# A change to a kernel

A Trainium2 kernel in raw Bass. Each change is traced through the code before it is run; then its result is given, and at the end why.

## The inputs

From the reference program:

~~~python
D_MODEL = 1024
BATCH = 1
SEQ = 128
DEPTH = 2
DEC_BATCH = 1
DEC_SEQ = 256
PAST_LEN = 128
GRID_W = 64
N_EVEN = (DEPTH + 1) // 2
N_ODD = DEPTH // 2
D_A = D_MODEL // 2
D_B = D_MODEL - D_A
A_HEADS = 4
A_DK = D_A // A_HEADS
A_DV = D_A // A_HEADS
B_HEADS = 8
B_DH = D_B // B_HEADS
NA_ROWS = 8
NA_COLS = 16
CHUNK = 32
Q_BLOCK = 128
CONV_W = 3
D_FF = ((8 * D_MODEL // 3 + 127) // 128) * 128
N_MOD = 9
AB_IN = 5 * D_A + 3 * D_B
EPS = 1e-6
LB_MAX = 1.0 - 1e-4
kernel_name = "hybrid_hgrn2_natten_shortconv_diffusion_step"
_drawn_inputs = setup_inputs
def setup_inputs(seed: int = 0) -> dict:
    key = jax.random.key(seed)
    ks = jax.random.split(key, 24)
    D = D_MODEL
    def nrm(k, shape, s):
        return jax.random.normal(k, shape, jnp.float32) * s
    return {
        'x_prompt': nrm(ks[0], (BATCH, SEQ, D), 1.0),
        'x_sample': nrm(ks[1], (DEC_BATCH, DEC_SEQ, D), 1.0),
        'c': nrm(ks[2], (DEC_BATCH, D), 1.0),
        'state_hgrn': nrm(ks[3], (DEC_BATCH, N_EVEN, 2, A_HEADS, A_DK, A_DV), 0.5),
        'cache_k': nrm(ks[4], (DEC_BATCH, N_EVEN, B_HEADS, PAST_LEN, B_DH), 1.0),
        'cache_v': nrm(ks[5], (DEC_BATCH, N_EVEN, B_HEADS, PAST_LEN, B_DH), 1.0),
        'c_ctx': nrm(ks[6], (D,), 1.0),
        'mod_w': nrm(ks[7], (DEPTH, D, N_MOD * D), D ** -0.5),
        'mod_b': nrm(ks[8], (DEPTH, N_MOD * D), 0.02),
        'norm_pre': 1.0 + nrm(ks[9], (DEPTH, 3, D), 0.02),
        'norm_post': 1.0 + nrm(ks[10], (DEPTH, 3, D), 0.02),
        'ffn_w_in': nrm(ks[11], (DEPTH, 2, D, 2 * D_FF), D ** -0.5),
        'ffn_w_out': nrm(ks[12], (DEPTH, 2, D_FF, D), D_FF ** -0.5),
        'ab_w_in': nrm(ks[13], (N_EVEN, D, AB_IN), D ** -0.5),
        'ab_w_out': nrm(ks[14], (N_EVEN, D_A + D_B, D), (D_A + D_B) ** -0.5),
        'a_lb': nrm(ks[15], (N_EVEN, 2, D_A), 1.0),
        'a_gnorm': 1.0 + nrm(ks[16], (N_EVEN, A_DV), 0.02),
        'b_rpb': nrm(ks[17], (N_EVEN, B_HEADS, 2 * NA_ROWS - 1, 2 * NA_COLS - 1), 0.1),
        'cv_w_in': nrm(ks[18], (N_ODD, D, 3 * D), D ** -0.5),
        'cv_conv': nrm(ks[19], (N_ODD, CONV_W, D), CONV_W ** -0.5),
        'cv_w_out': nrm(ks[20], (N_ODD, D, D), D ** -0.5),
    }
def setup_inputs(seed=0):
    import zlib
    import numpy as np
    out = dict(_drawn_inputs(seed))
    spreads = {}
    factors = {'norm_post': 2.95, 'a_gnorm': 4.979, 'b_rpb': 5.025}
    for name, (base, spread) in spreads.items():
        noise = np.random.default_rng([zlib.crc32(name.encode()), seed]).standard_normal(out[name].shape)
        drawn = base * np.exp(spread * noise) if base else spread * noise
        out[name] = __import__('jax').numpy.asarray(drawn.astype(out[name].dtype))
    for name, factor in factors.items():
        out[name] = (out[name] * factor).astype(out[name].dtype)
    return out
~~~

## The kernel

This version passes the check below. Parts that the changes do not touch are left out, as marked.

~~~python
from contextlib import ExitStack
import numpy as np
import concourse.bass as bass
from concourse import mybir
P = 128
D_MODEL, SEQ, DEC_SEQ, DEPTH = 1024, 128, 256, 2
NT = SEQ + DEC_SEQ
GROUPS = ((0, SEQ), (SEQ, NT))
KD = D_MODEL // P
D_FF = 2816
KF = D_FF // P
D_A = D_MODEL // 2
# ... lines 13 to 16 left out
TOKS = NT // P
UNITS = HEADS_A * TOKS
EPS = 1e-6
LB_MAX = 1.0 - 1e-4
# ... lines 21 to 26 stand in the diff
I32 = mybir.dt.int32
ALU = mybir.AluOpType
# ... lines 29 to 32 left out
SUBLAYERS = (("ffn", 0), ("even", 0), ("ffn", 1), ("ffn", 2), ("odd", 0), ("ffn", 3))
HALF = (0.5, 1.0, 0.5, 0.5, 1.0, 0.5)
BETWEEN = ("modB", "modD", "modE", "modH", "modJ")
MOD_GROUPS = {"mod0": 2, "modA": 1, "modK": 1, "modL": 1, "modB": 1, "modC": 6, "modD": 1, "modE": 1, "modG": 1,
              "modH": 1, "modI": 1, "modJ": 1}
def first_group(st):
    names = list(MOD_GROUPS)
    return sum(MOD_GROUPS[n] for n in names[:names.index(st)])
OPEN_BANK = (7, 6, 4, 7)
MOD_BANK = [7, 6, 7, 3, 2, 6, 5, 2, 3, 2, 3, 2, 6, 6, 7, 6, 0, 6]
# ... lines 43 to 46 left out
def constants():
# ... lines 48 to 57 left out
    order = np.concatenate([np.arange(64)[::-1], 64 + np.arange(64)[::-1]])
    return np.eye(P, dtype=np.float32), masks, window[order]
def ring_order():
    def run(st, a, b):
        return [(st, n) for n in range(a, b)]
    order = run("mod0", 0, 2) + run("in0", 0, 2) + run("mod0", 2, 8) + run("in0", 2, 22)
    order += run("modA", 0, 4) + run("out0", 0, 5) + run("modK", 0, 4) + run("out0", 5, 9) + run("modL", 0, 4)
    order += run("out0", 9, 12)
    for s in range(1, 6):
        kind, middle = SUBLAYERS[s][0], {3: ("modG", 4), 4: ("modI", 4)}
        order += run(f"in{s}", 0, 2) + run(BETWEEN[s - 1], 0, 4)
        if kind == "even":
            order += run(f"in{s}", 2, 6) + run("modC", 0, 2) + run(f"in{s}", 6, 7) + run("modC", 2, 4)
            order += run(f"in{s}", 7, 9) + run("modC", 4, 8) + run(f"in{s}", 9, 10)
            for q in range(4):
                order += run("modC", 8 + 4 * q, 12 + 4 * q) + run(f"in{s}", 10 + q, 11 + q)
            order += run(f"in{s}", 14, 16)
        else:
            order += run(f"in{s}", 2, IN_SLOTS[kind])
# ... lines 77 to 87 stand in the diff
            freed.append(("mod", mod))
        else:
            split += 1
            freed.append(("split", split))
    for st in stages:
        stages[st]["n"] = sum(1 for at in place if at[0] == st)
    return stages, freed, place
def trunk(nc, x_prompt, x_sample, c, state_hgrn, cache_k, cache_v, c_ctx, mod_w, mod_b, norm_pre, norm_post,
# ... lines 96 to 98 left out
    stages, freed, place = plan()
    ctx = ExitStack()
    with ctx:
        def sb(name, shape, dt=F32):
            return ctx.enter_context(nc.sbuf_tensor(name, shape, dt))
        def sem(name):
            return ctx.enter_context(nc.semaphore(name))
        X = sb("X", [P, KD, NT])
        RAW = sb("RAW", [P, RING, 8, 256])
        WH = sb("WH", [P, 4, 8, P], F32R)
        WL = sb("WL", [P, 4, 8, P], F32R)
        TT = sb("TT", [P, 4, NT])
        SQ = sb("SQ", [P, 2, NT])
        with nc.sbuf_tensor("BELOW_KPL", [P, 512], F32):
            with nc.sbuf_tensor("KPL", [P, 4, P], F32R) as KPL:
                pass
        SUMS = sb("SUMS", [P, 3 * NT])
        ACC, ROOT, RSTD = (SUMS[:, i * NT:(i + 1) * NT] for i in range(3))
        IDENT = sb("IDENT", [P, P])
        ONES = sb("ONES", [P, P])
# ... lines 119 to 122 left out
        ROWS = sb("ROWS", [P, 256])
        MOD = sb("MOD", [P, 144, 2])
        CA = sb("CA", [P, 6, KD, 2])
        CC = sb("CC", [P, 6, KD, 2])
# ... lines 127 to 133 stand in the diff
        HH = sb("HH", [P, KD, NT], F32R)
        HL = sb("HL", [P, KD, NT], F32R)
        MIX_WORDS = 17152
        with nc.sbuf_tensor("AH", [P, KF, NT], F32R) as AH:
            with nc.sbuf_tensor("AL", [P, KF, NT], F32R) as AL:
                pass
        with ExitStack() as over_mix:
            def under(name, *shape):
                return over_mix.enter_context(nc.sbuf_tensor(name, [P, *shape], F32R))
            BQH, BKH = under("BQH", 4, NT), under("BKH", 4, NT)
            under("BELOW_KPH", 4 * NT + 384)
# ... lines 145 to 150 stand in the diff
            v = MIX[:, at:at + n]
            if len(shape) == 2:
# ... lines 153 to 165 left out
        QF, KFW, FF, FB, KBW, V, G = (mix(AT0 + i * W15, 4, NT) for i in range(7))
# ... lines 167 to 170 left out
        ST = mix(3 * W15 + 384, 8, P)
# ... lines 172 to 176 left out
        CB, CG = mix(0, KD, PADDED), mix(KD * PADDED, KD, PADDED)
        U = mix(2 * KD * PADDED, 2, PADDED)
# ... lines 179 to 183 left out
        bank = [ctx.enter_context(nc.psum_tensor(f"bank{i}", [P, 512], F32)) for i in range(8)]
# ... lines 185 to 189 left out
        half_ready = sem("half_ready")
        half_used = sem("half_used")
# ... lines 192 to 194 left out
        mod_cols = sem("mod_cols")
# ... lines 196 to 208 left out
        stat_done = sem("stat_done")
# ... lines 210 to 216 left out
        h_ready = sem("h_ready")
# ... lines 218 to 222 left out
        out_done = sem("out_done")
        out_sqy = sem("out_sqy")
        sq_added = sem("sq_added")
        y_added = sem("y_added")
        xy_done = sem("xy_done")
        xy_added = sem("xy_added")
# ... lines 229 to 237 left out
        cat_hi, cat_ready = sem("cat_hi"), sem("cat_ready")
# ... lines 239 to 246 left out
        pads_set, conv_step, conv_done = sem("pads_set"), sem("conv_step"), sem("conv_done")
# ... lines 248 to 266 left out
                return cols(ab_w_out[0], n * 256), 8
            return cols((cv_w_in if st.startswith("in") else cv_w_out)[0], n * 256), 8
# ... lines 269 to 284 stand in the diff
        def split_dve(e, st, jj, nk, i=0):
            out = []
            p, _ = ring_at(st, jj)
# ... lines 288 to 297 stand in the diff
            kind = SUBLAYERS[int(st[-1])][0]
            return min(8, KF - 8 * (n % 3)) if kind == "ffn" and st.startswith("out") else 8
        def ahead(e, split, s, part, n):
            st, n2 = f"{part}{s}", n + 2
            if n2 >= stages[st]["n"]:
                if part == "out" and s == 5 or part == "in" and SUBLAYERS[s][0] == "even":
                    return [lambda: None] * 2
                st, n2 = f"in{s + 1}" if part == "out" else f"out{s}", n2 - stages[st]["n"]
            return split(e, st, n2, out_nk(st, n2))
        def ffn_pairs(e, body, after_first):
            body(0, 0)
            after_first()
            with e.Fori(0, 3) as i:
# ... lines 311 to 356 stand in the diff
            return bank[tau % 4 if tau < 12 else tau % 2 if tau < 24 else 4 + tau % 4]
        def two_halves(t, other, at, blocks, b, left=0, right=None):
            a, z = t.rearrange("p h n -> p (h n)"), other.rearrange("p h n -> p (h n)")
# ... lines 360 to 372 left out
        def _(sp):
            def load(st, jj, src, nk, i=0):
                p, _ = ring_at(st, jj)
# ... lines 376 to 383 left out
            for st, n in ring_order():
# ... lines 385 to 388 left out
                elif n == 8:
                    f, m = SUBLAYERS[int(st[-1])][1], stages[st]["m"]
                    w = ffn_w_in[f // 2, f % 2].rearrange("(k p) n -> p k n", p=P)
                    with sp.Fori(0, 2) as i:
                        for j in range(8, 14):
                            sp.wait_ge(half_ready, i * 12 + 2 * (m + j - RING + 1))
# ... lines 395 to 397 left out
        def _(pool):
            pool.memset(ONES[:], 1.0)
            pool.memset(COND[:], 0.0)
            pool.memset(W7[:], 1.0)
            pool.memset(EPSC[:], EPS).then_inc(const_set, 1)
            def first_splits(st):
                pool.wait_ge(half_ready, 2 * stages[st]["m"])
# ... lines 405 to 417 stand in the diff
            pool.dma_start(CV, cache_v[0, 0].rearrange("h t d -> t h d")).then_inc(ctx_landed, 16)
# ... lines 419 to 427 left out
            for h in range(HEADS_B):
# ... lines 429 to 433 left out
                pool.tensor_tensor(BIAS[h % 2], rows, WINDOW[:].rearrange("p (a b) -> p a b", a=1)
                                   .broadcast_to([P, 6, GRID_W]), ALU.add).then_inc(bias_ready, 1)
                if h < HEADS_B - 2:
                    pool.wait_ge(bias_ready, h + 1)
# ... lines 438 to 445 stand in the diff
            rows = [(PAR_MOD, mod_b.rearrange("l (t p) -> (l t) p", p=P)),
# ... lines 447 to 454 left out
            for r0, src in rows:
                done, n = 0, src.shape[0]
                while done < n:
                    tile, at = divmod(r0 + done, P)
                    k = min(n - done, P - at)
                    act.dma_start(PS[at:at + k, tile, :], src[done:done + k, :]).then_inc(setup_landed, 16)
# ... lines 461 to 472 left out
            def mod_rows_out(g):
                B = bank[MOD_BANK[g]]
# ... lines 475 to 483 left out
            def root(src, at, when):
                act.wait_ge(*when)
                act.activation(STAT[:, at, :], src, ACT.Sqrt, bias=EPSC[:, 0:1],
                               scale=1.0 / D_MODEL).then_inc(root_done, 1)
# ... lines 488 to 519 left out
            def tile_squares(s, st, n, b, d):
                act.wait_ge(half_used, used(st, n, b))
                B = bank[4 + d % 4]
# ... lines 523 to 525 left out
                act.activation(o2, cols3(B), ACT.Square).then_inc(out_sq, 1)
# ... lines 527 to 530 left out
                if d >= 3:
                    act.wait_ge(y_added, 6 * s + d - 2)
# ... lines 533 to 535 left out
            def tile_scaled(s, OUT, d):
                for g, (t0, t1) in enumerate(GROUPS):
                    a = act.activation(OUT[:, d, t0:t1], bank[4 + d % 4][:, t0:t1], ACT.Copy,
                                       scale=CC[:, s, d, g:g + 1])
                a.then_inc(out_done, 1)
            def out_tile(s, OUT, st, n, b, d):
                tile_squares(s, st, n, b, d)
# ... lines 543 to 554 stand in the diff
                if s == 5:
                    return
                root(STAT[:, 4, :], 5, (sum_step, 5 * (s + 1)))
                high_parts(s + 1, 2)
                mod_rows_out(between(s + 1))
            def ffn(s):
                f, st = SUBLAYERS[s][1], f"in{s}"
                def pair(i, j):
                    nxt = [split_act(act, st, j + 2 + q, 8, i) for q in range(2)] if j < 20 else \
                        [split_act(act, f"out{s}", q, 8) for q in range(2)]
                    base = 22 * f + j
                    for b in range(2):
                        nxt[0][b]()
                        act.wait_ge(half_used, i * 12 + used(st, j, b))
                        act.wait_ge(gated, i * 6 + (base + b + 1))
                        act.activation(TT[:, b, :], cols3(bank[b]), ACT.Silu).then_inc(silu_done, 1)
# ... lines 571 to 800 left out
        def _(dve):
# ... lines 802 to 846 left out
            def full(s, d):
                dve.wait_ge(h_scaled, 8 * s + d + 1)
                if d >= 2:
                    dve.wait_ge(h_ready, 8 * s + d - 1)
# ... lines 851 to 854 left out
            def low(s, d):
                dve.wait_ge(h_full, 8 * s + d + 1)
                dve.wait_ge(h_hi, 8 * s + d + 1)
                dve.tensor_tensor(HL[:, d, :], TT[:, 2 + d % 2, :], HH[:, d, :].bitcast(F32),
                                  ALU.subtract).then_inc(h_ready, 1)
            def add_terms(s, d, OUT):
                if d == 0 and s == 5:
                    return
                if d == 0:
# ... lines 864 to 870 stand in the diff
                dve.tensor_tensor(ACC[:], ACC[:], SQ[:, d % 2, :], ALU.add).then_inc(sq_added, 1)
# ... lines 872 to 874 left out
                dve.wait_ge(y_added, 6 * s + d - 1)
                dve.tensor_tensor(RSTD[:], RSTD[:], TT[:, 2 + d % 2, :], ALU.add).then_inc(y_added, 1)
                dve.wait_ge(out_done, 4 + 8 * s + d + 1)
                dve.wait_ge(xy_added, 6 * s + d - 1)
                dve.tensor_tensor(TT[:, 0, :], X[:, d, :], OUT[:, d, :], ALU.mult).then_inc(xy_done, 1)
                dve.wait_ge(xy_done, 8 * s + d + 1)
                dve.tensor_tensor(ROOT[:], ROOT[:], TT[:, 0, :], ALU.add).then_inc(xy_added, 1)
            def scale_y(s, OUT, d):
                dve.wait_ge(row_bcast, 2 * s + 2)
                dve.wait_ge(out_done, 4 + 8 * s + d + 1)
                dve.tensor_tensor(OUT[:, d, :], OUT[:, d, :], cols3(bank[4]), ALU.mult).then_inc(y_scaled, 1)
            def add_y(OUT, d, n):
# ... lines 887 to 895 stand in the diff
                one_over(0, 2 * s + 2)
                if s == 5:
                    scale_y(s, OUT, 0)
                    for d in range(KD):
                        if d < 7:
# ... lines 901 to 907 stand in the diff
                dve.tensor_tensor(a, sum_y2, r, ALU.mult).then_inc(sum_step, 1)
                dve.wait_ge(sum_step, 5 * s + 1)
                dve.scalar_tensor_tensor(a, sum_xy, 2.0, a, ALU.mult, ALU.add).then_inc(sum_step, 1)
                dve.wait_ge(sum_step, 5 * s + 2)
                dve.tensor_tensor(q, a, r, ALU.mult).then_inc(sum_step, 1)
# ... lines 913 to 925 left out
                for d in range(1, KD):
# ... lines 927 to 930 left out
                    low(s, d - 1)
# ... lines 932 to 938 stand in the diff
                    nxt = [split_dve(dve, st, j + 2 + q, 8, i) for q in range(2)] if j < 20 else \
                        [split_dve(dve, f"out{s}", q, 8) for q in range(2)]
# ... lines 941 to 943 left out
                    for b in range(2):
                        nxt[1][b]()
                        dve.wait_ge(silu_done, i * 6 + (2 + base + b + 1))
                        dve.wait_ge(half_used, i * 12 + used(st, j + 1, b))
                        dve.wait_ge(act_ready, i * 6 + (base + b + 1))
                        dve.tensor_tensor(TT[:, 2 + b, :], TT[:, b, :], cols3(bank[2 + b]),
                                          ALU.mult).then_inc(gated, 1)
                    for b in range(2):
                        dve.wait_ge(act_hi, i * 6 + (base + b + 1))
                        at = bass.ds(i * 6 + (j + b), 1)
                        dve.tensor_tensor(AL[:, at, :], TT[:, 2 + b:3 + b, :], AH[:, at, :].bitcast(F32),
                                          ALU.subtract).then_inc(act_ready, 1)
# ... lines 956 to 966 left out
            def even(s):
# ... lines 968 to 1120 left out
                for h in range(HEADS_A):
                    dve.wait_ge(o_root, h + 1)
                    dve.reciprocal(RSTD[:], ROOT[:]).then_inc(o_step, 1)
# ... lines 1124 to 1126 left out
                    dve.tensor_tensor(FF[:, h, :], FF[:, h, :], RSTD[:], ALU.mult).then_inc(o_step, 1)
                    dve.wait_ge(o_step, 3 * h + 2)
                    dve.scalar_tensor_tensor(FF[:, h, :], FF[:, h, :], PAR[:, PAR_GN:PAR_GN + 1], G[:, h, :],
                                             ALU.mult, ALU.mult).then_inc(o_step, 1)
                head_lo(HEADS_A - 1)
                dve.wait_ge(half_ready, 2 * stages[f"out{s}"]["m"] + 4)
                for n_ in range(3):
                    for b in range(2):
                        ahead(dve, split_dve, s, "out", n_)[b]()
                        add_terms(s, 2 * n_ + b, OUTM)
                turnover(s, OUTM, 3)
            def odd(s):
                for t in (CB, CG, U):
                    for at in (0, SEQ + 1, PADDED - 1):
                        x = dve.memset(t[:, :, at:at + 1], 0.0)
                x.then_inc(pads_set, 1)
                dve.wait_ge(pads_set, 1)
                def conv_lo(d):
                    dve.wait_ge(cat_hi, 8 + d + 1)
                    dve.wait_ge(conv_done, d + 1)
                    for g, (t0, t1) in enumerate(GROUPS):
                        x = dve.tensor_tensor(HL[:, d, t0:t1], CG[:, d, t0 + 1 + g:t1 + 1 + g],
                                              HH[:, d, t0:t1].bitcast(F32), ALU.subtract)
                    x.then_inc(cat_ready, 1)
                for tau in range(24):
                    if tau % 2 == 0:
                        for half in ahead(dve, split_dve, s, "in", tau // 2):
                            half()
                    if tau == 3:
                        coefficients(between(s))
                    if tau < 16:
                        continue
                    d = tau - 16
                    if d == 6:
                        conv_lo(0)
# ... lines 1162 to 1166 left out
                    dve.wait_ge(half_used, used(f"in{s}", tau // 2, tau % 2))
# ... lines 1168 to 1231 left out
        def _(pe):
# ... lines 1233 to 1238 left out
            def mod_pair(st, n, steps=range(KD)):
                k = 4 * first_group(st) + n
                g, q = divmod(k, 4)
                (p0, uses0), (p1, uses1) = ring_at(st, n), ring_at(st, n + 1)
                if q == 0 and steps[0] == 0:
                    for earlier in range(g - 1, -1, -1):
                        if MOD_BANK[earlier] == MOD_BANK[g]:
                            pe.wait_ge(mod_cols, earlier + 1)
                            break
                pe.wait_ge(raw_landed[p0], 16 * (uses0 + 1))
                pe.wait_ge(raw_landed[p1], 16 * (uses1 + 1))
                at = (q // 2) * P
                for kk in steps:
                    for strip in range(4):
                        half = slice((strip % 2) * P, (strip % 2) * P + P)
                        mm = pe.matmul(bank[MOD_BANK[g]][32 * strip:32 * strip + 32, at:at + P], COND[:, kk, :],
                                       RAW[:, (p0, p1)[strip // 2], kk, half], start=(kk == 0), stop=(kk == KD - 1))
                if steps[-1] == KD - 1:
                    mm.then_inc(mod_used, 2)
            def open_piece(n):
                (p0, uses0), (p1, uses1) = ring_at("mod0", 2 * n), ring_at("mod0", 2 * n + 1)
                if n == 3:
                    pe.wait_ge(open_cols, 1)
                pe.wait_ge(raw_landed[p0], 16 * (uses0 + 1))
                pe.wait_ge(raw_landed[p1], 16 * (uses1 + 1))
                for kk in range(KD):
                    for strip in range(4):
                        half = slice((strip % 2) * P, (strip % 2) * P + P)
                        mm = pe.matmul(bank[OPEN_BANK[n]][32 * strip:32 * strip + 32, 0:P], COND[:, kk, :],
                                       RAW[:, (p0, p1)[strip // 2], kk, half], start=(kk == 0), stop=(kk == KD - 1))
                mm.then_inc(mod_used, 2)
            def open_turn(n):
                pick = IDENT[:].rearrange("p (q r) -> p q r", r=32)[:, :, 0:2]
                pe.wait_ge(open_rows, n + 1)
                pe.matmul(bank[OPEN_BANK[n]][:, 0:8].rearrange("p (q g) -> p q g", g=2),
                          ROWS[:, n % 2 * P:n % 2 * P + P], pick, start=True, stop=True).then_inc(open_turned, 1)
            def mod_turn(g):
                pick = IDENT[:].rearrange("p (q r) -> p q r", r=32)[:, :, 0:2]
                B = bank[MOD_BANK[g]]
                pe.wait_ge(mod_rows, g + 1)
                for h in range(2):
                    mm = pe.matmul(B[:, 8 * h:8 * h + 8].rearrange("p (q g) -> p q g", g=2),
                                   ROWS[:, h * P:(h + 1) * P], pick, start=True, stop=True)
                mm.then_inc(mod_turned, 1)
            def mod_group(st):
                mod_pair(st, 0)
                mod_pair(st, 2)
            def sums(B, src, weights, columns, opens=False, closes=False):
                for t in range(TOKS):
                    mm = pe.matmul(B[:, columns(t)], src[:, t * P:(t + 1) * P], weights(t),
                                   start=opens and t == 0, stop=closes and t == TOKS - 1)
                return mm
            def spread(B, at):
                for t in range(TOKS):
                    mm = pe.matmul(B[:, t * P:(t + 1) * P], STAT[:, at, t:t + 1].broadcast_to([P, P]), IDENT[:],
                                   start=True, stop=True)
                mm.then_inc(row_bcast, 1)
# ... lines 1296 to 1349 stand in the diff
                    base = 22 * f + j
                    if j == 0:
# ... lines 1352 to 1363 left out
                mods_at = {0: {-1: "modA", 3: "modK", 7: "modL"}, 3: {-1: "modG"}}.get(s, {})
                def quarter_pair(i, jj):
                    for j in jj:
                        r = j % 3
                        for b in range(2):
                            t = (2 * (j // 3) + b) % 4
                            if r == 0:
                                pe.wait_ge(out_done, i * 4 + (8 * s + 2 * (j // 3) + b + 1))
                            if b == 0:
# ... lines 1373 to 1402 stand in the diff
                        pe.wait_ge(s_exp, tau - 1)
                    elif tau == 26:
# ... lines 1405 to 1411 left out
                    part = AB_ORDER[tau // 2] // 2
                    if part not in (3, 7):
# ... lines 1414 to 1422 stand in the diff
                        for kk in range(KD):
                            pe.matmul(out, HH[:, kk, tok], WH[:, k:k + 2, kk, :], start=(kk == 0), stop=False)
                            pe.matmul(out, HL[:, kk, tok], WH[:, k:k + 2, kk, :], start=False, stop=False)
                            mm = pe.matmul(out, HH[:, kk, tok], WL[:, k:k + 2, kk, :], start=False,
                                           stop=(kk == KD - 1))
                    if tau % 2:
                        mm.then_inc(half_used, 2)
# ... lines 1430 to 1432 left out
                for tau in range(4, 12):
                    proj(tau)
                    if tau == 5:
                        pe.wait_ge(ctx_landed, 32)
                        pe.wait_ge(mod_cols, between(s) + 1)
# ... lines 1438 to 1558 left out
                pe.wait_ge(mod_cols, first_group("modD"))
# ... lines 1560 to 1566 left out
                for h in range(HEADS_A):
                    pe.wait_ge(st_ready, 4 * h + 4)
                    for t in (1, 2):
                        out = bank[h][:, t * P:(t + 1) * P]
                        first = (ST[:, h, :], KFW[:, h, P:2 * P])
                        last = (ST[:, 4 + h, :], KBW[:, h, P:2 * P])
                        pe.matmul(out, first[t - 1], QF[:, h, t * P:(t + 1) * P], start=False, stop=False)
                        mm = pe.matmul(out, last[2 - t], QB[:, h, t * P:(t + 1) * P], start=False, stop=(t == 2))
# ... lines 1575 to 1583 stand in the diff
                    pass
                out_small(s)
                turnover(s)
            def odd(s):
                first_four(s)
                mod_turn(between(s))
                for tau in range(4, 24):
# ... lines 1591 to 1593 left out
                        pe.wait_ge(proj_out, 32 + tau - 3)
# ... lines 1595 to 1601 stand in the diff
                pe.wait_ge(mod_cols, first_group("modI") + 1)
                turnover(s)
            pe.sem_inc(silu_done, 2)
            pe.sem_inc(out_done, 4)
            pe.wait_ge(cond_ready, 1)
            open_piece(0)
            pe.wait_ge(x_landed, 16 * TOKS)
# ... lines 1609 to 1649 left out
~~~

## The check

Each version is built for the chip and then run in the instruction-level simulator with its race detector on. The run must end, and the outputs must be finite and agree with the reference within bounds. A version can fail by a data race, a semaphore race, a deadlock, NaN or inf, wrong values, a read of memory that it has not written, or a refusal by the build. The simulator fills memory that was never written with NaN and refuses most reads of bytes that still belong to an earlier tile.

## Change 1, to the kernel above

~~~diff
--- before.py
+++ after.py
@@ -21,6 +21,7 @@
 LEVELS = 7
 PADDED = NT + 3
 RING = 6
+SUM_COLS = 48
 NEG = -1e30
 F32 = mybir.dt.float32
 F32R = mybir.dt.float32r
@@ -77,11 +78,13 @@
         order += run(middle[s][0], 0, middle[s][1]) if s in middle else []
         order += run(f"out{s}", 0, OUT_SLOTS[kind])
     return order
+def leads(st):
+    return st.startswith("in") and st != "in0"
 def plan():
     stages, freed, place, split, mod = {}, [], {}, 0, 0
     for st, n in ring_order():
         if st not in stages:
-            stages[st] = dict(m=split, q=mod)
+            stages[st] = dict(m=split, q=mod, apart=sum(1 for other in stages if leads(other)))
         place[st, n] = len(freed)
         if st.startswith("mod"):
             mod += 1
@@ -127,7 +130,7 @@
         LBT = sb("LBT", [P, 4, 8])
         SMALL = sb("SMALL", [P, 3, 4])
         STAT = sb("STAT", [P, 8, TOKS])
-        W7 = sb("W7", [P, 2, 2])
+        W7 = sb("W7", [P, 2, 2, SUM_COLS])
         EPSC = sb("EPSC", [P, 1])
         with nc.sbuf_tensor("OUTF", [P, KD, NT], F32) as OUTF:
             pass
@@ -145,6 +148,12 @@
             KPH = under("KPH", 4, P)
             under("BELOW_BQL", 512 + 5 * 4 * NT)
             BQL, BKL = under("BQL", 4, NT), under("BKL", 4, NT)
+        LEAD_AT = {s: (1792, 2816, 3840, 4864) if s in (2, 5) else (1792, 8448, 9472, 10496) for s in range(1, 6)}
+        def lead(at):
+            with ExitStack() as over:
+                over.enter_context(nc.sbuf_tensor(f"BELOW_LEAD{at}", [P, at], F32))
+                return over.enter_context(nc.sbuf_tensor(f"LEAD{at}", [P, 8, P], F32R))
+        LEAD = {at: lead(at) for at in sorted({at for s in LEAD_AT for at in LEAD_AT[s]})}
         MIX = sb("MIX", [P, MIX_WORDS])
         def mix(at, *shape):
             n = int(np.prod(shape))
@@ -269,16 +278,30 @@
         AB_ORDER = [10, 11, 12, 13, 14, 15, 2, 3, 4, 5, 0, 1, 6, 7, 8, 9]
         def used(st, n, b):
             return 4 + 2 * (stages[st]["m"] + n) + b + 1
+        def w_high(st, h):
+            if leads(st) and h < 2:
+                return LEAD[LEAD_AT[int(st[-1])][h]]
+            return WH[:, place_of(st, h)]
+        def w_low(st, h):
+            if leads(st) and h < 2:
+                return LEAD[LEAD_AT[int(st[-1])][2 + h]]
+            return WL[:, place_of(st, h)]
+        def place_of(st, h):
+            return (2 * (stages[st]["m"] - stages[st]["apart"]) + h - 2 * leads(st)) % 4
+        def place_free(st, h):
+            at = 2 * stages[st]["m"] + h
+            if leads(st) and h < 2:
+                return at - h
+            return at - 1 if leads(st) and h < 6 else at + 1
         def split_act(e, st, jj, nk, i=0):
             yield_b = []
             p, uses = ring_at(st, jj)
-            m = stages[st]["m"] + jj
             for b in range(2):
                 def half(b=b):
                     if b == 0:
                         e.wait_ge(raw_landed[p], (i + uses + 1) * 16)
-                    e.wait_ge(half_used, i * 12 + (2 * m + b + 1))
-                    e.activation(WH[:, (2 * m + b) % 4, 0:nk, :], RAW[:, p, 0:nk, b * P:(b + 1) * P],
+                    e.wait_ge(half_used, i * 12 + place_free(st, 2 * jj + b))
+                    e.activation(w_high(st, 2 * jj + b)[:, 0:nk, :], RAW[:, p, 0:nk, b * P:(b + 1) * P],
                                  ACT.Copy).then_inc(half_hi, 1)
                 yield_b.append(half)
             return yield_b
@@ -288,10 +311,10 @@
             m = stages[st]["m"] + jj
             for b in range(2):
                 def half(b=b):
-                    k = (2 * m + b) % 4
                     e.wait_ge(half_hi, i * 12 + (2 * m + b + 1))
-                    e.tensor_tensor(WL[:, k, 0:nk, :], RAW[:, p, 0:nk, b * P:(b + 1) * P],
-                                    WH[:, k, 0:nk, :].bitcast(F32), ALU.subtract).then_inc(half_ready, 1)
+                    e.tensor_tensor(w_low(st, 2 * jj + b)[:, 0:nk, :], RAW[:, p, 0:nk, b * P:(b + 1) * P],
+                                    w_high(st, 2 * jj + b)[:, 0:nk, :].bitcast(F32),
+                                    ALU.subtract).then_inc(half_ready, 1)
                 out.append(half)
             return out
         def out_nk(st, n):
@@ -311,46 +334,47 @@
                 for j in (2, 4, 6):
                     body(i, j)
             body(0, 20)
-        def pe_half(e, st, jj, xh, xl, nk, out, first, last, i=0):
+        def pe_half(e, st, jj, xh, xl, nk, out, first, last, i=0, within=None):
             H = 2 * stages[st]["m"] + jj
             e.wait_ge(half_ready, i * 12 + (H + 1))
-            k = H % 4
+            hi, lo = w_high(st, jj), w_low(st, jj)
             for kk in range(nk):
-                e.matmul(out, WH[:, k, kk, :], xh(kk), start=(first and kk == 0), stop=False)
-                e.matmul(out, WH[:, k, kk, :], xl(kk), start=False, stop=False)
-                mm = e.matmul(out, WL[:, k, kk, :], xh(kk), start=False, stop=(last and kk == nk - 1))
+                e.matmul(out, hi[:, kk, :], xh(kk), start=(first and kk == 0), stop=False)
+                e.matmul(out, hi[:, kk, :], xl(kk), start=False, stop=False)
+                mm = e.matmul(out, lo[:, kk, :], xh(kk), start=False, stop=(last and kk == nk - 1))
+                if within and kk in within:
+                    within[kk]()
             mm.then_inc(half_used, 1)
-        def pe_four(e, st, outs, order, high_ready, ready, tail):
+        def pe_four(e, st, outs, order, high_ready, ready, by_bank):
             H = 2 * stages[st]["m"]
-            kh = [(H + b) % 4 for b in range(4)]
-            high_ready(order[0])
-            for b in range(4):
-                e.wait_ge(half_ready, H + b + 1)
-                e.matmul(outs[b], WH[:, kh[b], order[0], :], HH[:, order[0], :], start=True, stop=False)
-                e.matmul(outs[b], WL[:, kh[b], order[0], :], HH[:, order[0], :], start=False, stop=False)
-            ready(order[0])
-            for b in range(4):
-                e.matmul(outs[b], WH[:, kh[b], order[0], :], HL[:, order[0], :], start=False, stop=False)
-            yield
-            for kk in order[1:len(order) - tail]:
+            hi, lo = [w_high(st, b) for b in range(4)], [w_low(st, b) for b in range(4)]
+            for n, kk in enumerate(order):
+                last = n == len(order) - 1
+                high_ready(kk)
+                if last and by_bank:
+                    ready(kk)
+                    for b in range(4):
+                        e.matmul(outs[b], hi[b][:, kk, :], HH[:, kk, :], start=False, stop=False)
+                        e.matmul(outs[b], lo[b][:, kk, :], HH[:, kk, :], start=False, stop=False)
+                        e.matmul(outs[b], hi[b][:, kk, :], HL[:, kk, :], start=False, stop=True).then_inc(half_used, 1)
+                    yield
+                    return
+                for b in range(4):
+                    if n == 0:
+                        e.wait_ge(half_ready, H + b + 1)
+                    e.matmul(outs[b], hi[b][:, kk, :], HH[:, kk, :], start=(n == 0), stop=False)
+                    e.matmul(outs[b], lo[b][:, kk, :], HH[:, kk, :], start=False, stop=False)
+                yield
                 ready(kk)
                 for b in range(4):
-                    e.matmul(outs[b], WH[:, kh[b], kk, :], HH[:, kk, :], start=False, stop=False)
-                    e.matmul(outs[b], WH[:, kh[b], kk, :], HL[:, kk, :], start=False, stop=False)
-                    e.matmul(outs[b], WL[:, kh[b], kk, :], HH[:, kk, :], start=False, stop=False)
+                    mm = e.matmul(outs[b], hi[b][:, kk, :], HL[:, kk, :], start=False, stop=last)
+                    if last:
+                        mm.then_inc(half_used, 1)
                 yield
-            for kk in order[len(order) - tail:]:
-                ready(kk)
-            for b in range(4):
-                for kk in order[len(order) - tail:]:
-                    last = kk == order[-1]
-                    e.matmul(outs[b], WH[:, kh[b], kk, :], HH[:, kk, :], start=False, stop=False)
-                    e.matmul(outs[b], WH[:, kh[b], kk, :], HL[:, kk, :], start=False, stop=False)
-                    mm = e.matmul(outs[b], WL[:, kh[b], kk, :], HH[:, kk, :], start=False, stop=last)
-                mm.then_inc(half_used, 1)
-            yield
         def cols3(t):
             return t[:, 0:NT]
+        def sum_of(B, k):
+            return B[:, 0:6 * SUM_COLS].rearrange("p (t k n) -> p t k n", t=TOKS, k=2)[:, :, k, 0]
         hh = lambda kk: HH[:, kk, :]
         hl = lambda kk: HL[:, kk, :]
         def ab_bank(tau):
@@ -405,13 +429,9 @@
                 for n in range(2):
                     for half in split_dve(pool, st, n, 8):
                         half()
-            def half_low(st):
-                pool.wait_ge(half_ready, 2 * stages[st]["m"] + 3)
-                split_dve(pool, st, 1, 8)[1]()
             first_splits("in0")
             pool.dma_start(LMASK[:], level_masks).then_inc(masks_landed, 16)
             pool.dma_start(WINDOW[:], window_mask).then_inc(masks_landed, 16)
-            half_low("in1")
             pool.wait_ge(masks_landed, 16 * 2)
             pool.wait_ge(h_ready, 16)
             pool.dma_start(CKR, cache_k[0, 0].rearrange("h t d -> t h d")).then_inc(ctx_landed, 16)
@@ -438,8 +458,6 @@
                     bias_load(h + 2)
             pool.wait_ge(pv_done, 24)
             pool.dma_start(ST, state_hgrn[0, 0].rearrange("w h k v -> k (w h) v")).then_inc(state_landed, 16)
-            for s in range(2, 6):
-                half_low(f"in{s}")
         @block.scalar
         def _(act):
             act.dma_start(IDENT[:], identity).then_inc(setup_landed, 16)
@@ -543,12 +561,12 @@
                 tile_scaled(s, OUT, d)
             def turnover(s, OUT, n):
                 st = f"out{s}"
-                nxt = ahead(act, split_act, s, "out", n)
+                if s < 5:
+                    for half in split_act(act, f"in{s + 1}", 1, 8):
+                        half()
                 out_tile(s, OUT, st, n, 0, 6)
-                nxt[0]()
                 tile_squares(s, st, n, 1, 7)
-                nxt[1]()
-                root(bank[0][:, 0:6].rearrange("p (t k) -> p k t", k=2)[:, 0, :], 0, (stat_done, 2 * s + 1))
+                root(sum_of(bank[0], 0), 0, (stat_done, 2 * s + 1))
                 if s < 5:
                     act.wait_ge(xy_done, 8 * s + 8)
                 tile_scaled(s, OUT, 7)
@@ -864,7 +882,8 @@
                     dve.wait_ge(out_done, 4 + 8 * s + 1)
                     dve.tensor_tensor(ROOT[:], X[:, 0, :], OUT[:, 0, :], ALU.mult).then_inc(xy_done, 1)
                     dve.wait_ge(coef_ready, 3 * s + 3)
-                    dve.tensor_tensor(W7[:, :, 1], CC[:, s, 7, :], CC[:, s, 7, :], ALU.mult)
+                    last = CC[:, s, 7, :].rearrange("p (g n) -> p g n", n=1).broadcast_to([P, 2, SUM_COLS])
+                    dve.tensor_tensor(W7[:, :, 1, :], last, last, ALU.mult)
                     return
                 dve.wait_ge(out_sq, 8 * s + d + 1)
                 dve.wait_ge(sq_added, 6 * s + d - 1)
@@ -887,9 +906,10 @@
                 dve.wait_ge(y_scaled, n)
                 dve.tensor_tensor(X[:, d, :], X[:, d, :], OUT[:, d, :], ALU.add).then_inc(x_new, 1)
             def turnover(s, OUT, n):
+                if s < 5:
+                    for half in split_dve(dve, f"in{s + 1}", 1, 8):
+                        half()
                 add_terms(s, 6, OUT)
-                if s < 5:
-                    split_dve(dve, f"in{s + 1}", 1, 8)[0]()
                 if s < 5:
                     dve.wait_ge(out_sq, 8 * s + 8)
                     dve.tensor_tensor(TT[:, 1, :], X[:, 7, :], cols3(bank[7]), ALU.mult).then_inc(xy_done, 1)
@@ -901,7 +921,7 @@
                             scale_y(s, OUT, d + 1)
                         add_y(OUT, d, 8 * s + d + 1)
                     return
-                sum_y2, sum_xy = bank[0][:, 0:6].rearrange("p (t k) -> p k t", k=2)[:, 1, :], bank[1][:, 0:3]
+                sum_y2, sum_xy = sum_of(bank[0], 1), sum_of(bank[1], 0)
                 r, a, q = STAT[:, 1, :], STAT[:, 2, :], STAT[:, 3, :]
                 dve.wait_ge(rstd_done, 2 * s + 2)
                 dve.wait_ge(stat_done, 2 * s + 2)
@@ -932,7 +952,6 @@
                     if d == 1:
                         full(s, d)
                 low(s, KD - 1)
-                dve.wait_ge(half_ready, 2 * stages[f"in{s}"]["m"] + 4)
             def ffn(s):
                 f, st = SUBLAYERS[s][1], f"in{s}"
                 def pair(i, j):
@@ -1296,54 +1315,58 @@
             def first_four(s):
                 steps = pe_four(pe, f"in{s}", [cols3(bank[b]) for b in range(4)], range(KD),
                                 lambda kk: pe.wait_ge(h_hi, 8 * s + kk + 1),
-                                lambda kk: pe.wait_ge(h_ready, 8 * s + kk + 1), 1)
+                                lambda kk: pe.wait_ge(h_ready, 8 * s + kk + 1), False)
                 if s == 0:
                     open_piece(1)
-                next(steps)
-                if s == 0:
-                    open_turn(1)
-                if s:
-                    mod_pair(BETWEEN[s - 1], 2, range(2 if SUBLAYERS[s - 1][0] == "ffn" else 5, KD))
-                for kk, _ in enumerate(steps, 1):
-                    if s == 0 and kk in (1, 3):
-                        open_piece((kk + 3) // 2)
-                    if s == 0 and kk in (2, 4):
-                        open_turn((kk + 2) // 2)
+                for n, _ in enumerate(steps):
+                    if s and n < 4:
+                        fill(s - 1, 12 + n, 13 + n)
+                    if s == 0 and n in (1, 5, 9):
+                        open_turn((n + 3) // 4)
+                    if s == 0 and n in (3, 7):
+                        open_piece((n + 5) // 4)
+            def fill(s, a, b):
+                for n in (0, 2):
+                    k0, k1 = max(a, 4 * n), min(b, 4 * n + KD)
+                    if k0 < k1:
+                        mod_pair(BETWEEN[s], n, range(k0 - 4 * n, k1 - 4 * n))
+            one = lambda t: ONES[:, 0:SUM_COLS]
+            group = lambda t: min(t, 1)
+            def sum_at(t, k):
+                return slice((2 * t + k) * SUM_COLS, (2 * t + k + 1) * SUM_COLS)
+            def sums_early(s):
+                def squares():
+                    pe.wait_ge(sq_added, 6 * s + 6)
+                    sums(bank[0], ACC, one, lambda t: sum_at(t, 0), opens=True)
+                def squares_y():
+                    pe.wait_ge(y_added, 6 * s + 6)
+                    sums(bank[0], RSTD, one, lambda t: sum_at(t, 1))
+                def products():
+                    pe.wait_ge(xy_added, 6 * s + 6)
+                    sums(bank[1], ROOT, one, lambda t: sum_at(t, 0), opens=True)
+                steps = (2, 3, 4) if SUBLAYERS[s][0] == "ffn" else (3, 4, 6)
+                return dict(zip(steps, (squares, squares_y, products) if s < 5 else (squares,)))
             def turnover(s):
-                early = 0 if SUBLAYERS[s][0] == "ffn" else 3
-                if early:
+                if s < 5:
                     pe.wait_ge(out_done, 4 + 8 * s + 7)
-                    mod_pair(BETWEEN[s], 0, range(early))
-                one = lambda t: ONES[:, 0:1]
-                group = lambda t: min(t, 1)
-                pe.wait_ge(sq_added, 6 * s + 6)
-                sums(bank[0], ACC, one, lambda t: slice(2 * t, 2 * t + 1), opens=True)
-                if s < 5:
-                    pe.wait_ge(y_added, 6 * s + 6)
-                    sums(bank[0], RSTD, one, lambda t: slice(2 * t + 1, 2 * t + 2))
-                    pe.wait_ge(xy_added, 6 * s + 6)
-                    sums(bank[1], ROOT, one, lambda t: slice(t, t + 1), opens=True)
+                    fill(s, 0, 2)
                 pe.wait_ge(out_sq, 8 * s + 8)
                 if s < 5:
-                    sums(bank[0], SQ[:, 1, :], lambda t: W7[:, group(t), :], lambda t: slice(2 * t, 2 * t + 2),
-                         closes=True).then_inc(stat_done, 1)
+                    sums(bank[0], SQ[:, 1, :], lambda t: W7[:, group(t), :, :].rearrange("p k n -> p (k n)"),
+                         lambda t: slice(2 * t * SUM_COLS, 2 * (t + 1) * SUM_COLS), closes=True).then_inc(stat_done, 1)
                     pe.wait_ge(xy_done, 8 * s + 8)
-                    sums(bank[1], TT[:, 1, :], lambda t: CC[:, s, 7, group(t):group(t) + 1],
-                         lambda t: slice(t, t + 1), closes=True).then_inc(stat_done, 1)
+                    sums(bank[1], TT[:, 1, :], lambda t: CC[:, s, 7, group(t):group(t) + 1].broadcast_to([P, SUM_COLS]),
+                         lambda t: sum_at(t, 0), closes=True).then_inc(stat_done, 1)
                 else:
-                    sums(bank[0], SQ[:, 1, :], one, lambda t: slice(2 * t, 2 * t + 1),
-                         closes=True).then_inc(stat_done, 1)
+                    sums(bank[0], SQ[:, 1, :], one, lambda t: sum_at(t, 0), closes=True).then_inc(stat_done, 1)
                 pe.wait_ge(rstd_done, 2 * s + 2)
                 spread(bank[4], 1)
                 if s == 5:
                     return
-                st = BETWEEN[s]
-                pe.wait_ge(out_done, 4 + 8 * s + 7)
-                mod_pair(st, 0, range(early, early + 3))
+                fill(s, 2, 6)
                 pe.wait_ge(rstd_done, 2 * s + 3)
                 spread(bank[5], 6)
-                mod_pair(st, 0, range(early + 3, KD))
-                mod_pair(st, 2, range(early + 2))
+                fill(s, 6, 12)
             def ffn(s):
                 f, st = SUBLAYERS[s][1], f"in{s}"
                 def pair(i, j):
@@ -1373,30 +1396,28 @@
                                 pe.wait_ge(act_ready, 2 + 22 * f + min(8 * r + 8, KF))
                             pe_half(pe, st, 2 * j + b, lambda kk: AH[:, 8 * r + kk, :],
                                     lambda kk: AL[:, 8 * r + kk, :], out_nk(st, j), cols3(bank[4 + t]),
-                                    r == 0, r == 2, i)
+                                    r == 0, r == 2, i, sums_early(s) if (j, b) == (11, 1) else None)
                 if mods_at:
                     mod_group(mods_at[-1])
-                    for n in range(12):
-                        if n - 4 in mods_at:
-                            pe.wait_ge(mod_cols, first_group(mods_at[n - 4]) + 1)
-                        quarter_pair(0, [n])
-                        if n - 1 in mods_at:
-                            mod_turn(first_group(mods_at[n - 1]))
-                        if n in mods_at:
-                            mod_group(mods_at[n])
-                else:
-                    with pe.Fori(0, 2) as i:
-                        quarter_pair(i, range(6))
+                for n in range(12):
+                    if n - 4 in mods_at:
+                        pe.wait_ge(mod_cols, first_group(mods_at[n - 4]) + 1)
+                    quarter_pair(0, [n])
+                    if n - 1 in mods_at:
+                        mod_turn(first_group(mods_at[n - 1]))
+                    if n in mods_at:
+                        mod_group(mods_at[n])
                 turnover(s)
-            def out_four(s, order, ready):
+            def out_four(s, order, high_ready, ready):
                 pe.wait_ge(out_done, 8 * s + 4)
-                return pe_four(pe, f"out{s}", [cols3(bank[4 + b]) for b in range(4)], order, ready, ready, 1)
+                return pe_four(pe, f"out{s}", [cols3(bank[4 + b]) for b in range(4)], order, high_ready, ready, True)
             def out_small(s):
                 for n in range(2, 4):
                     for b in range(2):
                         d = 2 * n + b
                         pe.wait_ge(out_done, 8 * s + d + 1)
-                        pe_half(pe, f"out{s}", d, hh, hl, 8, cols3(bank[4 + d % 4]), True, True)
+                        pe_half(pe, f"out{s}", d, hh, hl, 8, cols3(bank[4 + d % 4]), True, True,
+                                within=sums_early(s) if d == 7 else None)
             def even(s):
                 def proj(tau):
                     if tau in (24, 25):
@@ -1414,9 +1435,8 @@
                         pe_half(pe, f"in{s}", tau, hh, hl, 8, cols3(ab_bank(tau)), True, True)
                         return
                     j = tau // 2
-                    H = 2 * (stages[f"in{s}"]["m"] + j)
-                    k = H % 4
-                    pe.wait_ge(half_ready, H + 2)
+                    k = place_of(f"in{s}", 2 * j)
+                    pe.wait_ge(half_ready, 2 * (stages[f"in{s}"]["m"] + j) + 2)
                     for t in ((0, 1), (2,))[tau % 2]:
                         out = ab_bank(tau)[:, (t % 2) * 256:(t % 2) * 256 + 256].rearrange("p (b n) -> p b n", b=2)
                         tok = slice(t * P, (t + 1) * P)
@@ -1575,9 +1595,11 @@
                     mm.then_inc(o_mm, 1)
                     if h >= 1:
                         head_stat(h - 1)
-                def cat_wait(kk):
-                    pe.wait_ge(cat_ready, kk - 4 + 1 if kk >= 4 else 4 + kk + 1)
-                steps = out_four(s, (4, 5, 6, 7, 0, 1, 2, 3), cat_wait)
+                def cat_count(kk):
+                    return kk - 4 + 1 if kk >= 4 else 4 + kk + 1
+                steps = out_four(s, (4, 5, 6, 7, 0, 1, 2, 3), lambda kk: pe.wait_ge(cat_hi, cat_count(kk)),
+                                 lambda kk: pe.wait_ge(cat_ready, cat_count(kk)))
+                next(steps)
                 next(steps)
                 head_stat(HEADS_A - 1)
                 for _ in steps:
@@ -1595,7 +1617,8 @@
                     pe_half(pe, f"in{s}", tau, hh, hl, 8, cols3(bank[tau % 4]), True, True)
                 pe.wait_ge(conv_step, 4 * 4 + 1)
                 mod_group("modI")
-                for _ in out_four(s, range(KD), lambda kk: pe.wait_ge(cat_ready, 8 + kk + 1)):
+                for _ in out_four(s, range(KD), lambda kk: pe.wait_ge(cat_hi, 8 + kk + 1),
+                                  lambda kk: pe.wait_ge(cat_ready, 8 + kk + 1)):
                     pass
                 mod_turn(first_group("modI"))
                 out_small(s)
~~~

### Trace

1. Hunks in order.
- `SUM_COLS = 48`.
- `leads(st)` is true for in1..in5. `plan()` gains `apart`.
- `W7` grows to [P,2,2,48].
- `LEAD` tensors of [P,8,P] go at word offsets 1792.. over MIX.
- `w_high`, `w_low`, `place_of` and `place_free` replace `% 4` in `split_act`/`split_dve`.
- `pe_half` gains `within`; `pe_four` runs highs, then lows.
- `sum_of` reads banks 0 and 1.
- Pool loses `half_low`.
- ACT and DVE turnovers split slot 1 of in{s+1} first.
- `add_terms` writes the wide W7.
- DVE loses `wait_ge(half_ready, ... + 4)` after `low(s, KD - 1)`.
- PE: `fill`, `sums_early`, unrolled quarter pairs, `cat_hi` waits, and the even `proj` index.

2. Placement. For in1, `apart`=0 and h=2 gives `2m + 2 - 2`, the place after the last half of out0. For out1, `apart`=1 gives `2(m-1)+h`, which continues it. In the Fori bodies 12 halves per trip keep the index modulo 4. In the even `proj`, `place_of(st, 2j)` is even, so `k:k+2` stays within 4. Consistent.

3. `place_free`. half_used starts at 4, so half H used means H+5. For h=2..5 of in{s} the former tenant is global half base+h-6, count base+h-1, which is `at - 1`. For h>=6 the tenant is h-4, count `at + 1`. For h<2 the wait is base, meaning all but the last four out halves are used. These close.

4. Does the LEAD write in the FFN out stage hit live AH or AL? AH is words 0..8448 and AL 8448..16896. `(1792, 8448, 9472, 10496)` lies in AH[0..8) (0..3072) and AL[0..8) (8448..11520). Those are read in r=0 only; the last r=0 halves are 18 and 19 (j=9). Count base covers half 19. Closed by `return at - h`.

5. After a mixer, LEAD spans 1792..5888. For odd that is CB and CG. Half 3 of out4 comes after all `cat_ready` waits, and `conv_lo` reads CG before incrementing those. OUTM's address is left out, so nothing is claimed for it.

6. Can `sums_early` deadlock? In half (11,1), nk=6 and keys 2, 3, 4 are all reached. `sq_added` 6s+6 needs `add_terms(6)`, which needs ACT's squares of tile 6, which need half (11,0), already used by PE. DVE's preceding slot-1 split needs half_used base+2, that is half 21, also earlier. No cycle.

7. Sums arithmetic. The columns reach 6*48=288 of 512. Only t=0 of `squares` has start, clearing bank 0's bits; the others overwrite on clear bits, and the closing matmuls accumulate on set bits, as the Trainium skill's PSUM page states. `sum_of` picks columns 96t+48k, which match `sum_at`. In bank 1 only k=0 is written and read. `W7[:, :, 0, :]` keeps the Pool's 1.0.

8. modI uses bank 0 (MOD_BANK[16]=0), and `squares` now opens bank 0 inside `out_small(4)`, ahead of `pe.wait_ge(mod_cols, first_group("modI") + 1)`. Is the column read ordered? Its lines are left out. In the old code that wait stood before the sums that feed stat_done, which the ACT and DVE turnovers await, and the printed parts of those turnovers hold no column read. A read by ACT or DVE would thus sit in the odd body, ahead of their tile-6 work on an in-order queue. No fault can be shown.

9. `fill` covers 0-2, 2-6, 6-12 and then 12..15 in `first_four`: pair 0 steps 0..7 and pair 2 steps 0..7, each once. Bank 6 is awaited by `out_done, 4 + 8 * s + 7`. For s=0 the open turns at n=1, 5, 9 and pieces at 3, 7 fall after the same kk as before. Closed.

10. Who else touches LEAD words between the split and the end of `first_four`? For FFN, AH[4] starts at word 1536 and is written only after halves 0..3 are used. For s=1, BQH takes the first four tiles at 0..1536, below 1792. Destinations of CKR, CV and BIAS are left out.

11. For s=4, `LEAD_AT[4]` is `(1792, 8448, 9472, 10496)`, and `LEAD[1792]` is half 0's high part, words 1792..2816. LEAD and MIX share a base, since every BELOW_LEAD is released before `MIX = sb(...)`. `CB = mix(0, KD, PADDED)` has PADDED=387, so row d starts at 387d.

12. DVE's `odd(s)` begins, with nothing left out between, `for t in (CB, CG, U): for at in (0, SEQ + 1, PADDED - 1): x = dve.memset(t[:, :, at:at + 1], 0.0)`. CB columns 0, 129 and 386 give: d=4, 1934; d=5, 1935, 2064, 2321; d=6, 2322, 2451, 2708; d=7, 2709. All are inside 1792..2816. As LEAD offsets, 1934 is 142 (kk=1) and 2708 and 2709 are 916 and 917 (kk=7, offsets 896..1023).

13. Is that memset ordered after PE's reads? It follows `low(s, KD - 1)`, which increments h_ready to 8*4+8=40. PE waits for exactly this in `ready(7)` before `e.matmul(outs[b], hi[b][:, kk, :], HL[:, kk, :], ...)` with kk=7 and b=0, which reads LEAD words 2688..2816. DVE goes straight to the memsets with no wait on half_used. The removed half_ready wait would not have ordered them either, since PE increments half_used, not half_ready. In the old code `in4` half 0 sat in WH, outside MIX.

14. Could any other edge order them? `pads_set` is incremented by the memset and awaited by DVE afterwards, which gives PE's weight read no protection. The kk=7 read is released by the instruction just before the memsets, so both are open together on every schedule. A late read would also take zeros as weights, and wrong values might follow, but the overlap itself is the unordered access.

15. Weighing: placement, counts, sums and deadlock questions close. The certain fault is the CB pad memsets over `LEAD[1792]` in sublayer 4 while PE still reads half 0 of in4. The forecast is that the race detector reports a data race between the DVE memset and the PE matmul; wrong values rank behind it.

Verdict before the run: it fails with a data race (chance of passing: 4 in 100).

### Result

The version failed with a data race.

~~~text
RaceCondition: Single-core race (core 0)
WRITE(MIX) without proper synchronization with prior op READ(LEAD1792) which is PE instruction #7361, but this WRITE is only synchronized with PE instructions through #7264.
Prior Instruction I-12771 :  PE Matmult wait:S[h_ready]>=37 out=[dt.float32@bank0_set:[[512, 128], [1, 384]]] in=[dt.float32r@HL_set+1536:[[3072, 128], [1, 384]], dt.float32r@LEAD1792_set+512:[[1024, 128], [1, 128]]] start_tensor_calc=False stop_tensor_calc=False tile_size=(128, 128) tile_position=(0, 0) 
Current Instruction I-5466 : DVE Memset out=[dt.float32@MIX_set:[[17152, 128], [387, 8]]] mode=Const constant=0 
~~~

## Trying a fix

Steps 12 and 13 found this. `S[h_ready]>=37` with `LEAD1792_set+512` is half 0's kk=4 read, MIX words 2304 to 2431; the memset's row d=6, column 0, is word 2322. DVE is ordered only through PE #7264, before read #7361.

~~~diff
--- before.py
+++ after.py
@@ -1156,4 +1156,5 @@
                 turnover(s, OUTM, 3)
             def odd(s):
+                dve.wait_ge(half_used, used(f"in{s}", 0, 1))
                 for t in (CB, CG, U):
                     for at in (0, SEQ + 1, PADDED - 1):
~~~

The count `used("in4", 0, 1)` is 2m+6, reached at half 1's last matmul; in PE order every LEAD read of halves 0 and 1 precedes it. PE's remaining steps there need slots 0 and 1, already split, and h_ready 40, already given, so a deadlock is unlikely. The residual risk is a later fault in sublayers 4 and 5: the lead write over CB and CG, or modI's bank 0 columns beside the early sums. Chance of passing: 83 in 100.

The patched version passed the check.

The run confirms that the wait orders the pad memsets behind the weight reads; nothing ran on a chip. The patch cures the fault, waiting only for in4's halves 0 and 1. It gives up the overlap of `odd`'s pads and first slot-2 split with `first_four`. The pads might stand later, before DVE's tau 16 work, if no left-out line awaits `pads_set` or reads the pads earlier. The forecast omits that PE's remaining steps also include `fill(s - 1, 12 + n, 13 + n)`, which waits on `raw_landed`.

## Why change 1 failed

The deciding rule is that two accesses to the same words by different engines, one of them a write, need an ordering edge; it comes from the message. A count that releases the reader is not such an edge, since it says nothing of when the read ends. Before the change this half stood in `WH`, outside `MIX`. The Trainium skill's architecture page calls unsynced access to the same memory a real hazard. A chip could therefore multiply by zeroed weights (not run).

The trace in hindsight. Steps 11 to 14 decided it: the overlay, the pad offsets and the missing `half_used` wait. The trace singled out the kk=7 read, while the message names the kk=4 one. Both belong to the same unordered set; step 12 lists word 2322 but does not turn it into LEAD offset 530.

Step 8 (bank 0 and modI), the OUTM part of step 5 and the CKR, CV and BIAS part of step 10 rested on left-out lines. Step 10 also named only BQH, though BKH starts at word 1536 and crosses 1792; its write order is not printed. The patched version changes none of these lines, and its pass shows that the checker found nothing there.

To carry over. When weights move into a region that overlays another stage's buffers, list every later write to those words, including pad memsets at a stage's start, and check that each is ordered after the read has completed, for instance by the reader's "used" count or by a chain that starts from it, and not only after a count that releases the reader.
